# Hybrid state-space, recurrent, attention and MLP layer stack over 256 tokens

A Trainium2 kernel in raw Bass, and a series of changes to it. Each change is traced through the code, then its result is given.

The sync queue streams weight slabs from HBM into the four slots of RAW. ScalarE rounds each slab into WH and raises `hi_ready`; VectorE, for slots 0 to 2, and GpSimd, for slot 3, subtract to form the remainder WL and raise `lo_ready`, which also lets sync reload the slot. TensorE multiplies each block three times (high by high, high by low, low by high) into four rotating PSUM banks, and ScalarE and VectorE take the tiles out. Most intermediate activations live in one SBUF arena whose regions are reused from stage to stage, and attention scores, weights and outputs pass through the banks N4 to N7. Each engine has its own instruction stream, and explicit semaphore counts, fixed at build time or computed from `Fori` indices, order all of it.

## The inputs

The reference program's inputs, by name, type and shape:

~~~text
x: float32 [1, 256, 1024]
mix_pre_norm: float32 [1, 1024]
mix_post_norm: float32 [1, 1024]
w_in: float32 [1, 1024, 6672]
ssm_conv_w: float32 [1, 4, 1536]
ssm_conv_b: float32 [1, 1536]
ssm_dt_bias: float32 [1, 16]
ssm_a_log: float32 [1, 16]
ssm_d: float32 [1, 16]
ssm_norm: float32 [1, 1024]
w_proj_ssm: float32 [1, 1024, 1024]
lru_conv_w: float32 [1, 4, 1024]
lru_conv_b: float32 [1, 1024]
lru_wr: float32 [1, 16, 64, 64]
lru_br: float32 [1, 16, 64]
lru_wi: float32 [1, 16, 64, 64]
lru_bi: float32 [1, 16, 64]
lru_lambda: float32 [1, 1024]
w_proj_lru: float32 [1, 1024, 1024]
gate_b: float32 [1, 2, 1024]
w_out: float32 [1, 1024, 1024]
ffn_pre_norm: float32 [1, 1024]
ffn_post_norm: float32 [1, 1024]
w_ffn_up: float32 [1, 1024, 6144]
ffn_conv_w: float32 [1, 3, 6144]
ffn_conv_b: float32 [1, 6144]
w_ffn_down: float32 [1, 3072, 1024]
positions_2: int32 [1, 256]
norm_mix_2: float32 [2, 1024]
norm_mlp_2: float32 [2, 1024]
norm_final_2: float32 [1024]
w_in_ab_2: float32 [1, 1024, 3080]
b_forget_2: float32 [1, 8]
rel_bias_2: float32 [1, 8, 320]
w_out_ab_2: float32 [1, 1024, 1024]
w_in_cd_2: float32 [1, 1024, 2208]
q_norm_2: float32 [1, 384]
kv_norm_2: float32 [1, 256]
w_uq_2: float32 [1, 384, 768]
w_ukv_2: float32 [1, 256, 1024]
w_out_cd_2: float32 [1, 1024, 1024]
w_up_2: float32 [2, 1024, 4096]
w_down_2: float32 [2, 4096, 1024]
~~~

## The kernel

This version passes the check below. Parts that the changes do not touch are left out, as marked.

~~~python
import concourse.bass as bass
import numpy as np
from concourse import mybir
P = 128
T = 256
TB = T // P
D = 1024
KD = D // P
EPS = 1e-6
NEG = -1.0e30
CHUNK = 64
SSM_TILES = 8
XBC_TILES = 12
SSM_HEADS = 16
FFN_PAIRS = 24
MLP_TILES = 32
F_TILES = 16
HEADS = 8
N_REL = 320
Q_KT, KV_KT = 3, 2
R = 4
BLOCKS = 8
BANKS = 4
S3 = 3 * P
LAYERS = [
# ... lines 26 to 53 left out
FIRST, TILES, SLABS, LAST_UNIT = plan()
COUNT = {name: count for name, count, _ in LAYERS}
# ... lines 56 to 66 left out
COL, NCOL = columns()
TWO_PI = 6.283185307179586
TWO_PI_PARTS = (6.28125, 0.0019340515136718750, TWO_PI - 6.28125 - 0.0019340515136718750)
PI_DOWN = 3.1415925
ROUND = 12582912.0
NORMS = [
# ... lines 73 to 76 left out
NORM = {name: i for i, (name, _, _) in enumerate(NORMS)}
DIRECT = ("mix_pre", "ffn_pre", "mix2_0", "mlp2_0", "mlp2_1")
ADDS = [sum(n - 1 for name, n, _ in NORMS[:i] if name not in DIRECT) for i in range(len(NORMS) + 1)]
PARTS = [sum(n - 1 for name, n, _ in NORMS[:i] if name in DIRECT) for i in range(len(NORMS) + 1)]
SQ_SLOTS = 4
SQUARES = [sum(n for _, n, _ in NORMS[:i]) for i in range(len(NORMS) + 1)]
def build(nc, x_t, consts, positions, stream, lru_r, lru_i, rel, out_t):
    fp32, fp32r, bf16, i32 = mybir.dt.float32, mybir.dt.float32r, mybir.dt.bfloat16, mybir.dt.int32
    ALU, ACT = mybir.AluOpType, mybir.ActivationFunctionType
    sb = lambda name, *shape, dt=fp32: nc.alloc_sbuf_tensor(name, list(shape), dt)
    RAW = sb("weights_raw", P, R, BLOCKS * P)
    WH = sb("weights_hi", P, R, BLOCKS * P, dt=fp32r)
    WL = sb("weights_lo", P, R, BLOCKS * P, dt=fp32r)
    C = sb("consts", P, NCOL)
    X = sb("residual", P, KD, T)
    HH, HL = (sb(f"hidden_{part}", P, KD, T, dt=fp32r) for part in ("hi", "lo"))
    FH, FL = (sb(f"inner_{part}", P, F_TILES, T, dt=fp32r) for part in ("hi", "lo"))
    SQ = sb("squares", P, SQ_SLOTS, T)
    ACC = sb("square_sum", P, T)
    RS = sb("rstd", P, 3, T)
    A = sb("arena", P, 72, T)
# ... lines 98 to 106 left out
    S = sb("scores", P, 2, S3)
    M = sb("weights", P, 2, S3)
    PT = sb("weights_turned", P, 2, S3)
    ST = sb("stats", P, 2, 8)
    POS = sb("positions_sb", P, T, dt=i32)
    EPSC = sb("eps_column", P, 1)
    a = lambda lo, n: A[:, lo:lo + n, :]
    flat = lambda lo, n: A[:, lo:lo + n, :].rearrange("p a t -> p (a t)")
    XS, BC, XC, GATE, ZS, G = a(0, 8), a(8, 4), a(12, 8), a(20, 8), a(28, 8), a(36, 8)
    CBM = flat(8, 3).rearrange("p (g n) -> p g n", g=2)
    XDT = flat(44, 8).rearrange("p (b h d) -> p b h d", b=TB, d=64)
    YS, IG = a(52, 8), a(60, 8)
    TH, AG = XS, a(44, 8)
    MG = ZS
    Y = XC
    HT = a(68, 4)
    BLKR, BLKI = IG[:, :, 0:P], IG[:, :, P:T]
    CV = a(28, 4)
    SP = a(51, 5)
    Q, K = a(0, 8), a(8, 8)
    V = flat(16, 4).rearrange("p (b n) -> p b n", b=TB)
    Q2, K2 = a(20, 4), a(24, 4)
    V2 = flat(28, 4).rearrange("p (b n) -> p b n", b=TB)
    AQ, BK = a(32, 4), a(36, 4)
    CUM, NCUM = A[0:HEADS, 40, :], A[0:HEADS, 41, :]
    LAT = a(42, 5)
    KF, TQ, COS, SIN, KR, ANG = A[:, 47, :], A[:, 48, :], A[:, 49, :], A[:, 50, :], a(51, 2), a(20, 6)
    BIAS = flat(56, 12).rearrange("p (h n) -> p h n", n=S3)
    RT = a(0, 4)
    DT, ACS = sb("dt_steps", 16, T), sb("a_cumsum", 16, T)
    NEGA = sb("neg_a", 16, 1)
    COLS = sb("dt_columns", P, TB, 2, SSM_HEADS)
    LSP = sb("lru_softplus", P, 6, KD)
    HB = sb("half_biases", P, 32)
    NB = sb("neg_b_forget", HEADS, 1)
    bank = [nc.alloc_psum_tensor(f"bank{i}", [P, 512], fp32) for i in range(8)]
    N4, N5, N6, N7 = bank[4:]
    def sems(names):
        return [nc.alloc_semaphore(name) for name in names.split()]
    slab_in = [nc.alloc_semaphore(f"slab_in{s}") for s in range(R)]
# ... lines 147 to 151 left out
    lo_ready = [nc.alloc_semaphore(f"weights_lo_ready{s}") for s in range(R)]
# ... lines 153 to 174 left out
    def frees(layer, s):
        for n in range(COUNT[layer]):
            counts[s] = counts.get(s, 0) + 1
            FREE[FIRST[layer] + n] = (s, counts[s])
    def taken(layer, n=0):
        return FREE[FIRST[layer] + n][1]
# ... lines 181 to 190 left out
    for n in range(KD):
        FREE[FIRST["mix_out"] + n] = (squared, SQUARES[NORM["mix_post"]] + n + 1)
    def col(name, n=0, rows=slice(0, P)):
        return C[rows, COL[name] + n:COL[name] + n + 1]
    def col_n(name, n):
        return C[:, COL[name]:COL[name] + n]
    def dyn(i):
        return slice(i, i + 1) if isinstance(i, int) else bass.ds(i, 1)
    def tile_bank(layer, n):
        return bank[(FIRST[layer] + n) % BANKS]
    def unit_of(layer, n):
        return TILES[FIRST[layer] + n][1]
    def slab_of(layer, n):
        return TILES[FIRST[layer] + n][0][-1][0]
    def square_used(q):
# ... lines 206 to 210 left out
        return (ms_ready, i + 1) if k == n - 1 else (ms_part, PARTS[i] + k + 1)
    ALL_TABLES = 22
    block = nc.Block()
    with block:
        @block.sync
        def _(sp):
            for half in range(2):
                sp.dma_start(X[:, 4 * half:4 * half + 4, :], x_t[:, 4 * half:4 * half + 4, :]).then_inc(x_in[half], 16)
            sp.dma_start(C[:, :], consts).then_inc(consts_in, 16)
            for s in range(R):
                sp.dma_start(RAW[:, s, :], stream[s]).then_inc(slab_in[s], 16)
            turns = SLABS // R
            def reload(turn, s):
                sp.wait_ge(lo_ready[s], turn * 1)
                sp.dma_start(RAW[:, s, :], stream[turn * R + s]).then_inc(slab_in[s], 16)
            middle = (slab_of("k_fox", 0) + 2 * R) // R
            with sp.Fori(1, middle) as it:
                for s in range(R):
                    reload(it, s)
            for s in range(R):
                reload(middle, s)
                if s == 0:
                    sp.wait_ge(dtile_zero, 6)
                    sp.wait_ge(cum_ready, 4)
                for h in range(2 * s, 2 * s + 2):
                    row = 64 * (h % 2)
                    sp.dma_start(AQ[row + 1:row + 2, h // 2, :], CUM[h:h + 1, :]).then_inc(dtile_in, 16)
                    sp.dma_start(BK[row:row + 1, h // 2, :], NCUM[h:h + 1, :]).then_inc(dtile_in, 16)
            with sp.Fori(middle + 1, turns) as it:
                for s in range(R):
                    reload(it, s)
            for i in range(R * turns, SLABS):
                sp.wait_ge(lo_ready[i % R], i // R)
                sp.dma_start(RAW[:, i % R, :], stream[i]).then_inc(slab_in[i % R], 16)
            for k in range(KD):
                sp.wait_ge(out_ready, k + 1)
                sp.dma_start(out_t[:, k, :], Y[:, k, :]).then_inc(stored, 16)
            sp.wait_ge(stored, 16 * KD)
        @block.gpsimd
        def _(pool):
            pool.dma_start(POS[:, :], positions.to_broadcast([P, T])).then_inc(pos_in, 16)
            for tile, value in ((ones, 1.0), (EPSC, EPS)):
                pool.memset(tile[:, :], value).then_inc(tables, 1)
# ... lines 254 to 267 left out
            for tile, fill, base, row, colm in [(keep_incl, 0.0, 0, -1, 1), (keep_strict, 0.0, -1, -1, 1),
                                                (neg_strict, NEG, -1, -1, 1), (neg_causal, NEG, 0, 1, -1)]:
                for d in (0, 2):
                    part = tile[:, d * P:d * P + P]
                    pool.affine_select(out=part, in_=part, compare_op=ALU.is_ge, fill=fill, base=base,
                                       pattern=[[colm, P]], channel_multiplier=row).then_inc(tables, 1)
            for d in (0, 2):
                part = neg_chunk[:, d * P + CHUNK:d * P + P]
# ... lines 276 to 279 left out
            split = [R - 1]
            def split_slab(i, turn=0):
                pool.wait_ge(hi_ready, turn * R + (i + 1))
                pool.tensor_tensor(WL[:, R - 1, :], RAW[:, R - 1, :], WH[:, R - 1, :].bitcast(fp32), ALU.subtract).then_inc(lo_ready[R - 1], 1)
            def ahead(name, n):
                while split[0] < min(slab_of(name, n) + R, SLABS):
                    split_slab(split[0])
                    split[0] += R
            def through(name):
                turns = (min(slab_of(name, COUNT[name] - 1) + R, SLABS) - split[0] + R - 1) // R
                with pool.Fori(0, turns) as it:
                    split_slab(split[0], it)
                split[0] += R * turns
            through("proj_ssm")
            def recurrence_out(j):
                pool.wait_ge(scanned, j + 1)
                pool.tensor_tensor(GATE[:, j, :], XC[:, j, :], GATE[:, j, :], ALU.mult).then_inc(yb32, 1)
# ... lines 297 to 309 left out
            def post_add():
                for k in range(KD):
                    pool.wait_ge(y_normed, posts[0] + k + 1)
                    pool.tensor_tensor(X[:, k, :], X[:, k, :], Y[:, k, :], ALU.add).then_inc(x_ready, 1)
                posts[0] += KD
            posts = [0]
# ... lines 316 to 319 left out
                pool.wait_ge(bias_in, 16)
                pool.tensor_tensor(BIAS[:, h, :], BIAS[:, h, :], neg_chunk[:, :], ALU.add).then_inc(bias_ready, 1)
            through("ffn_up_a")
            pool.memset(AQ, 0.0).then_inc(dtile_zero, 1)
            ahead("ffn_down_a", 1)
            pool.memset(BK, 0.0).then_inc(dtile_zero, 1)
            ahead("ffn_down_a", 3)
            pool.wait_ge(dtile_zero, 2)
            pool.wait_ge(lo_ready[R - 1], split[0] // R)
            for base in (0, 64):
                pool.memset(AQ[base:base + 2], 1.0).then_inc(dtile_zero, 1)
                pool.memset(BK[base:base + 2], 1.0).then_inc(dtile_zero, 1)
            pool.wait_ge(dtile_zero, 6)
            through("ffn_down_b")
            post_add()
            through("mlp_down1b")
        @block.tensor
        def _(pe):
            def block_products(out, slot, blk, hi, lo, first, last, half=None):
                cols = slice(blk * P, blk * P + P)
                for n, (w, x) in enumerate(((WH, hi), (WH, lo), (WL, hi))):
                    w = w[:, slot, cols]
                    lhs, rhs = (w, x) if half is None else (x[:, half * P:half * P + P], w)
                    mm = pe.matmul(out, lhs, rhs, start=(first and n == 0), stop=(last and n == 2))
                return mm
            def dense_tile(t, hi, lo, token_major=False, ready=None):
# ... lines 346 to 351 left out
                for slab, blocks in pieces:
                    pe.wait_ge(lo_ready[slab % R], slab // R + 1)
                    for half in halves:
                        out = b[:, 0:T] if half is None else b[:, half * P:half * P + P]
# ... lines 356 to 361 left out
            def front(name, hi, lo, ready, count=3):
# ... lines 363 to 367 left out
                for k in range(KD):
                    pe.wait_ge(ready[0], ready[1] + k + 1)
                    for t in tiles:
                        slab, blocks = TILES[t][0][0]
                        if k == 0:
                            pe.wait_ge(lo_ready[slab % R], slab // R + 1)
                        mm = block_products(bank[t % BANKS][:, 0:T], slab % R, blocks[k][0], hi[:, k, :], lo[:, k, :], k == 0, k == KD - 1)
                        if k == KD - 1:
# ... lines 376 to 382 left out
            def loop_layer(name, hi, lo, per, ready=None):
# ... lines 384 to 393 left out
                with pe.Fori(1, COUNT[name] // per) as it:
                    for j in range(per):
                        pe.wait_ge(own, it * per + (first_taken + j - BANKS))
                        for s in range(slabs):
                            slab = s0 + j * slabs + s
                            pe.wait_ge(lo_ready[slab % R], it * (per * slabs // R) + (slab // R + 1))
                            for blk in range(BLOCKS):
                                k = s * BLOCKS + blk
# ... lines 402 to 530 left out
            def softmax_step(i, kind, n0, o0, q, k, v):
                if i < HEADS:
                    score_head(kind, n0 + i, i, q, k)
                if 1 <= i <= HEADS:
                    turn_head(n0 + i - 1)
                if 2 <= i <= HEADS + 1:
                    h = i - 2
                    weigh_head(o0 + h, h, v, PT[:, (n0 + h) % 2, :], pt_ready, n0 + h + 1)
            def softmax_over(name, ready, kind, n0, o0, q, k, v):
                score_head(kind, n0, 0, q, k)
                for i in range(HEADS + 2):
                    if i + 1 < HEADS:
                        score_head(kind, n0 + i + 1, i + 1, q, k)
                    if i < COUNT[name]:
                        dense_tile(FIRST[name] + i, FH, FL, ready=ready if i == 0 else None)
                    if 1 <= i <= HEADS:
                        turn_head(n0 + i - 1)
                    if 2 <= i:
                        h = i - 2
                        weigh_head(o0 + h, h, v, PT[:, (n0 + h) % 2, :], pt_ready, n0 + h + 1)
# ... lines 551 to 613 left out
        def _(act):
# ... lines 615 to 620 left out
            def ahead(name, n):
                while rounded[0] < min(slab_of(name, n) + R, SLABS):
                    round_slab(rounded[0])
                    rounded[0] += 1
# ... lines 625 to 633 left out
            def residual_square(name, k, count):
                act.wait_ge(x_ready, count)
                square(name, k, X[:, k, :])
            def round_next():
                round_slab(rounded[0])
                rounded[0] += 1
# ... lines 640 to 647 left out
            def softplus_exp(i, out, in_):
                act.wait_ge(sp_in, i + 1)
                act.activation(out, in_, ACT.Exp).then_inc(sp_exp, 1)
            def tile(name, n):
                act.wait_ge(unit, unit_of(name, n))
                return tile_bank(name, n)[:, 0:T]
# ... lines 654 to 667 left out
            def tap(name, n, out):
                act.activation(out, tile(name, n), ACT.Identity, bias=col(name + "_b", n),
                               scale=col(name + "_w", 4 * n + 3)).then_inc(conv0, 1)
            def silu(n):
                act.wait_ge(conv, n + 1)
                act.activation(A[:, n, :], A[:, n, :], ACT.Silu).then_inc(act_in, 1)
# ... lines 674 to 684 left out
            def decay(h):
                act.wait_ge(seg_ready, h + 1)
                act.activation(S[:, h % 2, :], S[:, h % 2, :], ACT.Exp).then_inc(decay_ready, 1)
# ... lines 688 to 696 left out
            def round_ya(k):
                act.wait_ge(yn_ready, k + 1)
                act.activation(FH[:, k, :], YS[:, k, :], ACT.Copy).then_inc(ya_hi, 1)
# ... lines 700 to 722 left out
            def round_yb(k):
                act.wait_ge(yb32, k + 1)
                act.activation(FH[:, KD + k, :], GATE[:, k, :], ACT.Copy).then_inc(yb_hi, 1)
# ... lines 726 to 737 left out
            def round_merged(k):
                act.wait_ge(mg32, k + 1)
                act.activation(FH[:, k, :], MG[:, k, :], ACT.Copy, scale=0.5).then_inc(mg_hi, 1)
# ... lines 741 to 756 left out
            c0 = taken("ffn_up_a")
            def ffn_turn(name, p0, it, first_turn, slab0):
                u0, turn = unit_of(name, 0), (0 if first_turn else it)
                for j in range(2):
                    p = it * 2 + (p0 + j)
                    for half in range(2):
                        at = p * 2 + half
                        round_slab(slab0 + 2 * j + half, turn, R)
                        act.wait_ge(unit, it * 4 + (u0 + 2 * j + half))
                        if half == 0 and not (first_turn and p0 == 0):
                            act.wait_ge(f_ready, p + (-1))
                        b = tile_bank(name, 2 * j + half)
                        act.activation(CV[:, 2 * j + half, :], b[:, 0:T], ACT.Identity,
                                       bias=C[:, dyn(at + COL["ffn_b"])], scale=C[:, dyn(at * 3 + (COL["ffn_w"] + 2))]).then_inc(conv0, 1)
                        if half == 0 and not (first_turn and j == 0):
                            act.wait_ge(f32_ready, p * 1)
                            act.activation(FH[:, dyn(it * 2 + (j - 1)), :], CV[:, 2 * ((j + 1) % 2), :], ACT.Copy).then_inc(f_hi, 1)
                    act.wait_ge(conv, p * 2 + c0)
                    act.activation(CV[:, 2 * j, :], CV[:, 2 * j, :], ACT.Gelu_apprx_tanh).then_inc(gelu_done, 1)
            def ffn_up(name, p0, following):
                slab0, turns = rounded[0], COUNT[name] // 4
                ffn_turn(name, p0, 0, True, slab0)
                with act.Fori(1, turns) as it:
                    ffn_turn(name, p0, it, False, slab0)
                rounded[0] += 4 * turns
                ahead(*following)
                act.wait_ge(f32_ready, p0 + 2 * turns)
                act.activation(FH[:, 2 * turns - 1, :], CV[:, 2, :], ACT.Copy).then_inc(f_hi, 1)
            ffn_up("ffn_up_a", 0, ("ffn_down_a", 0))
            for n in range(KD):
                ahead("ffn_down_a", n)
                act.activation(Y[:, n, :], tile("ffn_down_a", n), ACT.Copy).then_inc(evac, 1)
            ffn_up("ffn_up_b", F_TILES, ("ffn_down_b", 0))
            act.preload_act_table_set("sqrt_and_others")
# ... lines 791 to 800 left out
            def evac_tile(name, n, out, scale=1.0, rows=slice(0, P)):
                ahead(name, n)
                act.activation(out[rows, n, :], tile(name, n)[rows, :], ACT.Copy, scale=scale).then_inc(evac, 1)
            def evac_v(name, n, v):
                ahead(name, n)
                src = tile(name, n).rearrange("p (b n) -> p b n", b=TB)
                act.activation(v[:, :, n * P:n * P + P], src, ACT.Copy).then_inc(evac, 1)
            def out_pair(pair):
                act.wait_ge(pv_mm, 2 * pair + 2)
                act.activation(FH[:, pair % 8, :], N7[:, 0:T], ACT.Copy).then_inc(o_hi, 1)
            def softmax_step(i, n0, o0, scale):
                if i >= 4 and i % 2 == 0:
                    out_pair((o0 + i - 4) // 2)
                if i < HEADS:
                    n = n0 + i
                    act.wait_ge(s_bias, n + 1)
                    for qb, (lo, cols) in enumerate(((0, P), (P, T))):
                        act.activation(S[:, n % 2, lo:lo + cols], S[:, n % 2, lo:lo + cols], ACT.Exp,
                                       bias=ST[:, n % 2, 2 + qb:3 + qb], scale=scale,
                                       accum_out=ST[:, n % 2, 4 + qb:5 + qb]).then_inc(p_exp, 1)
                if 1 <= i <= HEADS:
                    n = n0 + i - 1
                    act.wait_ge(pt_mm, n + 1)
                    if n >= 2:
                        act.wait_ge(pv_mm, o0 + i - 2)
                    act.activation(PT[:, n % 2, :], N6[:, 0:S3], ACT.Copy).then_inc(pt_ready, 1)
            ahead("fa", 0)
            softplus_exp(2, SP[0:HEADS, 2, :], SP[0:HEADS, 1, :])
            for n in range(4):
                evac_tile("q_fox", n, Q, 0.125)
            for n in range(4):
                evac_tile("k_fox", n, K)
            for n in range(4):
                evac_v("v_fox", n, V)
            for n in range(4):
                evac_tile("q_chk", n, Q2, 0.125)
                softmax_step(n, 0, 0, 1.0)
            for n in range(4):
                evac_tile("k_chk", n, K2)
                softmax_step(n + 4, 0, 0, 1.0)
            for n in range(4):
                evac_v("v_chk", n, V2)
                if n < 3:
                    softmax_step(n + 8, 0, 0, 1.0)
            def softmax_over(name, n0, o0, scale):
                for i in range(HEADS + 3):
                    softmax_step(i, n0, o0, scale)
                    if i < COUNT[name]:
                        ahead(name, i)
            softmax_over("ab_out_a", 8, 8, 1.0)
            def residual_layer(name, norm, following=None):
                if norm:
                    act.preload_act_table_set("sqrt_and_others")
# ... lines 854 to 863 left out
            def mlp_up(name, f0):
                slab0, u0, e0 = rounded[0], unit_of(name, 0), taken(name)
                def relu(it, j, turn):
                    round_slab(slab0 + j, turn, R)
                    act.wait_ge(unit, it * 4 + (u0 + j))
                    act.wait_ge(f_ready, it * 4 + (f0 + j - 3))
                    act.activation(RT[:, j, :], tile_bank(name, j)[:, 0:T], ACT.Relu).then_inc(evac, 1)
                def round_square(it, j):
                    act.wait_ge(evac, it * 4 + (e0 + j))
                    act.activation(FH[:, dyn(it * 4 + j), :], RT[:, j % 4, :], ACT.Square).then_inc(f_hi, 1)
                with act.Fori(0, F_TILES // 4) as it:
                    for j in range(4):
                        relu(it, j, it)
                        round_square(it, j)
                rounded[0] += F_TILES
# ... lines 879 to 942 left out
        def _(dve):
            steps, split = [0], [0]
            stt, tt, ts = dve.scalar_tensor_tensor, dve.tensor_tensor, dve.tensor_scalar
            def link(ins):
                steps[0] += 1
                ins.then_inc(step, 1)
                dve.wait_ge(step, steps[0])
            def less(out, whole, part):
                return tt(out, whole, part.bitcast(fp32), ALU.subtract)
            def split_slab(i, turn=0, per=0):
                if i % R != R - 1:
                    dve.wait_ge(hi_ready, turn * per + (i + 1))
                    less(WL[:, i % R, :], RAW[:, i % R, :], WH[:, i % R, :]).then_inc(lo_ready[i % R], 1)
            def ahead(name, n):
                while split[0] < min(slab_of(name, n) + R, SLABS):
                    split_slab(split[0])
                    split[0] += 1
            def add_square(name, k):
                i = NORM[name]
                if k == 0 or name in DIRECT:
                    return
                sq = lambda n: SQ[:, (SQUARES[i] + n) % SQ_SLOTS, :]
                dve.wait_ge(squared, SQUARES[i] + k + 1)
                if k == 1:
                    if i:
                        dve.wait_ge(ms_ready, i)
                    tt(ACC[:, :], sq(0), sq(1), ALU.add).then_inc(added, 1)
                else:
                    dve.wait_ge(added, ADDS[i] + k - 1)
                    tt(ACC[:, :], ACC[:, :], sq(k), ALU.add).then_inc(added, 1)
            def rstd(name):
                i = NORM[name]
                dve.wait_ge(std_ready, i + 1)
                dve.reciprocal(RS[:, i % 3, :], RS[:, i % 3, :]).then_inc(rstd_ready, 1)
                dve.wait_ge(rstd_ready, i + 1)
                return RS[:, i % 3, :]
            def low_hidden(k, base, src):
                dve.wait_ge(h_hi, base + k + 1)
                less(HL[:, k, :], src[:, k % src.shape[1], :], HH[:, k, :]).then_inc(h_ready, 1)
            def split_next():
                split_slab(split[0])
                split[0] += 1
            def pre_norm(name, base, c=None, at=0, between=()):
                r = rstd(name)
                for k in range(KD):
                    stt(out=HT[:, k % 4, :], in0=X[:, k, :], scalar=col(c or name, at + k), in1=r, op0=ALU.mult, op1=ALU.mult).then_inc(h32, 1)
                    if k >= 1:
                        low_hidden(k - 1, base, HT)
                    if k in between:
                        split_next()
                low_hidden(KD - 1, base, HT)
            def softplus(part, i, v, src, bias, scale, t, out, s, bank_taken=None):
# ... lines 995 to 1011 left out
                if part == 2:
                    for n in (13, 11, 9, 7, 5, 3):
                        link(stt(out=p, in0=p, scalar=1 / n, in1=q, op0=ALU.add, op1=ALU.mult))
                    link(stt(out=p, in0=p, scalar=1.0, in1=e, op0=ALU.add, op1=ALU.mult))
                    stt(out=out, in0=p, scalar=2.0, in1=v, op0=ALU.mult, op1=ALU.add).then_inc(s, 1)
            split_slab(0)
            split[0] = 1
# ... lines 1019 to 1066 left out
            for n in range(KD):
# ... lines 1068 to 1072 left out
                if n == 1:
                    dve.wait_ge(cbt, 2)
                    for g in range(2):
                        tt(CBM[:, g, :], (N6, N7)[g][:, 0:S3], keep_incl[:, :], ALU.mult).then_inc(cbm_ready, 1)
                if n in (3, 5):
                    turned_xs((n - 3) // 2)
# ... lines 1079 to 1082 left out
            def decay_cb(h):
                dve.wait_ge(decay_ready, h + 1)
                if h >= 2:
                    dve.wait_ge(y_mm, h - 1)
                tt(M[:, h % 2, :], S[:, h % 2, :], CBM[:, h // 8, :], ALU.mult).then_inc(m_ready, 1)
            def skip(j):
                dve.wait_ge(y_mm, 2 * j + 2)
                stt(out=YS[:, j, :], in0=XS[:, j, :], scalar=col("skip", j), in1=(N6, N7)[j % 2][:, 0:T],
                    op0=ALU.mult, op1=ALU.add).then_inc(ys_ready, 1)
            def gate_y(j):
                dve.wait_ge(ys_ready, j + 1)
                dve.wait_ge(dve_take, taken("z", j))
                stt(out=YS[:, j, :], in0=YS[:, j, :], scalar=0.5, in1=ZS[:, j, :], op0=ALU.mult, op1=ALU.mult).then_inc(yg_ready, 1)
            for n in range(KD):
                ahead("lx", n)
# ... lines 1098 to 1102 left out
            for n in range(KD):
                ahead("z", n)
                dve.wait_ge(zs_ready, n + 1)
                stt(out=ZS[:, n, :], in0=ZS[:, n, :], scalar=1.0, in1=tile_bank("z", n)[:, 0:T], op0=ALU.add, op1=ALU.mult).then_inc(dve_take, 1)
                decay_args(8 + n)
                if n % 2 == 0:
# ... lines 1109 to 1112 left out
            def recurrence_in(j):
                dve.wait_ge(rg_ready, 2 * j + 2)
                stt(out=IG[:, j, :], in0=IG[:, j, :], scalar=1.0, in1=XC[:, j, :], op0=ALU.add, op1=ALU.mult).then_inc(ix_ready, 1)
            def low_ya(k):
                dve.wait_ge(ya_hi, k + 1)
                less(FL[:, k, :], YS[:, k, :], FH[:, k, :]).then_inc(ya_ready, 1)
            for n in range(KD):
# ... lines 1120 to 1126 left out
                if n in (4, 5):
                    r = rstd(("ssm0", "ssm1")[n - 4])
                    for k in range(4 * (n - 4), 4 * (n - 4) + 4):
                        stt(out=YS[:, k, :], in0=YS[:, k, :], scalar=col("ssm_norm", k), in1=r, op0=ALU.mult, op1=ALU.mult).then_inc(yn_ready, 1)
                if n >= 1:
                    recurrence_in(n - 1)
# ... lines 1133 to 1136 left out
            for n in range(KD):
# ... lines 1138 to 1140 left out
                dve.wait_ge(th_ready, n + 1)
                stt(out=TH[:, n, :], in0=HT[:, n % 4, :], scalar=1.0, in1=TH[:, n, :], op0=ALU.add, op1=ALU.mult).then_inc(m2_ready, 1)
                dve.wait_ge(unit, unit_of("proj_ssm", n))
                dve.wait_ge(evac, taken("g0", n))
                stt(out=MG[:, n, :], in0=G[:, n, :], scalar=1.0, in1=tile_bank("proj_ssm", n)[:, 0:T], op0=ALU.add, op1=ALU.mult).then_inc(dve_take, 1)
            def low_yb(k):
                dve.wait_ge(yb_hi, k + 1)
                less(FL[:, KD + k, :], GATE[:, k, :], FH[:, KD + k, :]).then_inc(yb_ready, 1)
            def recurrence(j):
                dve.wait_ge(bx_ready, j + 1)
                dve.tensor_tensor_scan(XC[:, j, :], AG[:, j, :], IG[:, j, :], 0.0, ALU.mult, ALU.add).then_inc(scanned, 1)
# ... lines 1152 to 1160 left out
            def low_merged(k):
                dve.wait_ge(mg_hi, k + 1)
                stt(out=FL[:, k, :], in0=MG[:, k, :], scalar=0.5, in1=FH[:, k, :].bitcast(fp32), op0=ALU.mult, op1=ALU.subtract).then_inc(mg_ready, 1)
            for n in range(KD):
                ahead("proj_lru", n)
                dve.wait_ge(unit, unit_of("proj_lru", n))
                dve.wait_ge(evac, taken("g1", n))
                stt(out=HT[:, n % 4, :], in0=G[:, n, :], scalar=1.0, in1=tile_bank("proj_lru", n)[:, 0:T], op0=ALU.add, op1=ALU.mult).then_inc(dve_take, 1)
                if n >= 1:
                    low_merged(n - 1)
            low_merged(KD - 1)
            def post_norm(name):
                r = rstd(name)
                for k in range(KD):
                    stt(out=Y[:, k, :], in0=Y[:, k, :], scalar=col(name, k), in1=r, op0=ALU.mult, op1=ALU.mult).then_inc(y_normed, 1)
            for n in range(KD):
                ahead("mix_out", n)
                add_square("mix_post", n)
            post_norm("mix_post")
            pre_norm("ffn_pre", 8)
            ahead("ffn_up_a", 0)
            first_start, first_conv = started[0], taken("ffn_up_a") - 1
            def low_inner(k, j, count):
                dve.wait_ge(f_hi, count)
                less(FL[:, dyn(k), :], CV[:, 2 * j, :], FH[:, dyn(k), :]).then_inc(f_ready, 1)
            def ffn_turn(name, p0, it, first_turn, slab0):
                turn = 0 if first_turn else it
                for j in range(2):
                    p = it * 2 + (p0 + j)
                    for half in range(2):
                        split_slab(slab0 + 2 * j + half, turn, R)
                        dve.wait_ge(conv0, p * 2 + (first_start + 1 + half))
                        b, out = tile_bank(name, 2 * j + half), CV[:, 2 * j + half, :]
                        for back in (1, 2):
                            last = stt(out=out[:, back:T], in0=b[:, 0:T - back], scalar=C[:, dyn((p * 2 + half) * 3 + (COL["ffn_w"] + 2 - back))],
                                       in1=out[:, back:T], op0=ALU.mult, op1=ALU.add)
                            if back == 1:
                                last.then_inc(tap_done, 1)
                                dve.wait_ge(tap_done, p * 2 + (half + 1))
                        last.then_inc(conv, 1)
                        if half == 0 and not (first_turn and j == 0):
                            low_inner(it * 2 + (j - 1), (j + 1) % 2, p * 1)
                    dve.wait_ge(gelu_done, p * 1 + 1)
                    dve.wait_ge(conv, p * 2 + (first_conv + 2))
                    tt(CV[:, 2 * j, :], CV[:, 2 * j, :], CV[:, 2 * j + 1, :], ALU.mult).then_inc(f32_ready, 1)
            def ffn_up(name, p0, following):
                slab0, turns = split[0], COUNT[name] // 4
                ffn_turn(name, p0, 0, True, slab0)
                with dve.Fori(1, turns) as it:
                    ffn_turn(name, p0, it, False, slab0)
                split[0] += 4 * turns
                ahead(*following)
                low_inner(2 * turns - 1, 1, p0 + 2 * turns)
            ffn_up("ffn_up_a", 0, ("ffn_down_a", 0))
            for n in range(KD):
                ahead("ffn_down_a", n)
            ffn_up("ffn_up_b", F_TILES, ("ffn_down_b", 0))
            for n in range(KD):
                ahead("ffn_down_b", n)
                dve.wait_ge(evac, taken("ffn_down_a", n))
                dve.wait_ge(unit, unit_of("ffn_down_b", n))
                tt(Y[:, n, :], Y[:, n, :], tile_bank("ffn_down_b", n)[:, 0:T], ALU.add).then_inc(y_sum, 1)
                add_square("ffn_post", n)
            post_norm("ffn_post")
            pre_norm("mix2_0", 16, "mix2")
            rows = slice(0, HEADS)
            ts(NB[:, :], col("b_forget", rows=rows), -1.0, None, ALU.mult).then_inc(cum_ready, 1)
            def forget_part(part):
                if part == 0:
                    dve.wait_ge(unit, unit_of("fa", 0))
                    dve.wait_ge(cum_ready, 1)
                softplus(part, 2, SP[rows, 0, :], tile_bank("fa", 0)[rows, 0:T], NB[:, :], -1.0,
                         [SP[rows, 1, :], SP[rows, 2, :], SP[rows, 3, :]], SP[rows, 4, :], cum_ready, 2)
                if part == 2:
                    dve.wait_ge(cum_ready, 2)
                    dve.tensor_tensor_scan(NCUM, ones[rows, :], SP[rows, 4, :], 0.0, ALU.mult, ALU.add).then_inc(cum_ready, 1)
                    dve.wait_ge(cum_ready, 3)
                    ts(CUM, NCUM, -1.0, None, ALU.mult).then_inc(cum_ready, 1)
            ahead("fa", 0)
            forget_part(0)
            def out_pair(pair):
                dve.wait_ge(o_hi, pair + 1)
                less(FL[:, pair % 8, :], N7[:, 0:T], FH[:, pair % 8, :]).then_inc(o_ready, 1)
            def scores_max(kind, i, n0, scale):
                n = n0 + i
                dve.wait_ge(s_mm, (n if kind != "mla" else n + HEADS) + 1)
                if kind == "chk":
                    dve.wait_ge(bias_ready, i + 1)
                if n >= 2:
                    dve.wait_ge(p_norm, n - 1)
                add = {"fox": neg_causal[:, :], "mla": neg_chunk[:, :], "chk": BIAS[:, i, :]}[kind]
                b = (N4, N5)[n % 2]
                for qb, (lo, cols) in enumerate(((0, P), (P, T))):
                    dve.tensor_tensor_reduce(out=S[:, n % 2, lo:lo + cols], in0=b[:, lo:lo + cols], in1=add[:, lo:lo + cols],
                                             scale=1.0, scalar=-3.0e38, op0=ALU.add, op1=ALU.max,
                                             accum_out=ST[:, n % 2, qb:qb + 1]).then_inc(s_max, 1)
                dve.wait_ge(s_max, 2 * (n + 1))
                ts(ST[:, n % 2, 2:4], ST[:, n % 2, 0:2], -scale, None, ALU.mult).then_inc(s_bias, 1)
            def normalised(n):
                dve.wait_ge(p_exp, 2 * (n + 1))
                if n >= 2:
                    dve.wait_ge(pt_mm, n - 1)
                link(dve.reciprocal(ST[:, n % 2, 6:8], ST[:, n % 2, 4:6]))
                ts(M[:, n % 2, 0:P], S[:, n % 2, 0:P], ST[:, n % 2, 6:7], None, ALU.mult)
                ts(M[:, n % 2, P:S3], S[:, n % 2, P:S3], ST[:, n % 2, 7:8], None, ALU.mult).then_inc(p_norm, 1)
            def softmax_step(kind, i, n0, o0, scale, norm_first):
                if norm_first and 1 <= i <= HEADS:
                    normalised(n0 + i - 1)
                if i < HEADS:
                    scores_max(kind, i, n0, scale)
                if not norm_first and 1 <= i <= HEADS:
                    normalised(n0 + i - 1)
                if i >= 4 and i % 2 == 0:
                    out_pair((o0 + i - 4) // 2)
            for name in ("q_fox", "k_fox", "v_fox"):
                for n in range(4):
                    ahead(name, n)
                    if name == "q_fox" and n in (1, 2):
                        forget_part(n)
            for m, name in enumerate(("q_chk", "k_chk", "v_chk")):
                for n in range(4):
                    ahead(name, n)
                    if 4 * m + n < HEADS + 3:
                        softmax_step("fox", 4 * m + n, 0, 0, 1.0, True)
            def add_tile(name, n):
                ahead(name, n)
                dve.wait_ge(unit, unit_of(name, n))
                tt(X[:, n, :], X[:, n, :], tile_bank(name, n)[:, 0:T], ALU.add).then_inc(x_ready, 1)
            def softmax_over(name, kind, n0, o0, scale):
                for i in range(HEADS + 3):
                    softmax_step(kind, i, n0, o0, scale, False)
                    if i < COUNT[name]:
                        add_tile(name, i)
            def add_residual(name, norm=None):
                for n in range(COUNT[name]):
                    if norm:
                        dve.wait_ge(x_ready, taken(name, n) - KD)
                    add_tile(name, n)
                    if norm and n >= 1:
                        add_square(norm, n - 1)
                if norm:
                    add_square(norm, COUNT[name] - 1)
            softmax_over("ab_out_a", "chk", 8, 8, 1.0)
            def mlp_up(name, f0):
                slab0 = split[0]
                with dve.Fori(0, F_TILES // 4) as it:
                    for j in range(4):
                        split_slab(slab0 + j, it, R)
                        dve.wait_ge(evac, it * 4 + (taken(name) + j))
                        dve.wait_ge(f_hi, it * 4 + (f0 + j + 1))
                        tt(RT[:, j, :], RT[:, j, :], RT[:, j, :], ALU.mult).then_inc(relu_done, 1)
                        dve.wait_ge(relu_done, it * 4 + (f0 - FFN_PAIRS + j + 1))
                        less(FL[:, dyn(it * 4 + j), :], RT[:, j, :], FH[:, dyn(it * 4 + j), :]).then_inc(f_ready, 1)
                split[0] += F_TILES
            add_residual("ab_out_b", "mlp2_0")
# ... lines 1316 to 1336 left out
            dve.wait_ge(sin_ready, 2)
            ts(SIN[hi, :], SIN[hi, :], col("rope_sign", rows=hi), None, ALU.mult).then_inc(trig_ready, 1)
            dve.memset(TQ[0:64, :], 1.0).then_inc(trig_ready, 1)
            dve.wait_ge(trig_ready, 2)
# ... lines 1341 to 1347 left out
            def latent(name, k0, n):
                r = rstd(name)
                for k in range(k0, k0 + n):
                    stt(out=LAT[:, k, :], in0=LAT[:, k, :], scalar=col(name, k - k0), in1=r, op0=ALU.mult, op1=ALU.mult).then_inc(h32, 1)
            for n in range(KV_KT):
                ahead("c_kv", n)
# ... lines 1354 to 1363 left out
            def stick_step(i):
                if 1 <= i <= HEADS:
                    h, b = i - 1, (N5, N6)[(i - 1) % 2]
                    dve.wait_ge(arg_mm, h + 1)
                    if h >= 2:
                        dve.wait_ge(pv_mm, 16 + h - 1)
                    tt(M[:, h % 2, :], b[:, 0:S3], neg_strict[:, :], ALU.add).then_inc(arg_ready, 1)
                if i < HEADS:
                    h, b, s = i, (N5, N6)[i % 2], S[:, i % 2, :]
                    dve.wait_ge(z_ln, h + 1)
                    stt(out=s, in0=b[:, 0:S3], scalar=0.0, in1=s, op0=ALU.max, op1=ALU.add).then_inc(lm_ready, 1)
                    dve.wait_ge(lm_ready, 2 * h + 1)
                    tt(s, s, keep_strict[:, :], ALU.mult).then_inc(lm_ready, 1)
                if i >= 4 and i % 2 == 0:
                    out_pair(8 + (i - 4) // 2)
# ... lines 1379 to 1383 left out
            for n in range(HEADS):
                ahead("q_mla", n)
                dve.wait_ge(unit, unit_of("q_mla", n))
                tt(Q[:, n, :], tile_bank("q_mla", n)[:, 0:T], TQ, ALU.mult).then_inc(dve_take, 1)
                stick_step(n + 2)
            stick_step(HEADS + 2)
# ... lines 1390 to 1407 left out
            for k in range(KD):
                stt(out=Y[:, k, :], in0=X[:, k, :], scalar=col("final", k), in1=r, op0=ALU.mult, op1=ALU.mult).then_inc(out_ready, 1)
def features(v):
    return np.asarray(v).reshape(-1, P).T
def blocks(w):
    k, n = w.shape
    return w.reshape(k // P, P, n // P, P).transpose(2, 0, 1, 3).reshape(-1, P, P)
def kernel(**given):
# ... lines 1416 to 1441 left out
    def mlp(l):
        return [ups[l][:, :n_in], downs[l][:n_in], ups[l][:, n_in:], downs[l][n_in:]]
# ... lines 1444 to 1451 left out
    consts = np.zeros((P, NCOL), f32)
    def put(name, v, row=0):
        consts[row:row + v.shape[0], COL[name]:COL[name] + v.shape[1]] = v
    def taps(w):
        return w.reshape(len(w), -1, P).transpose(2, 1, 0).reshape(P, -1)
# ... lines 1457 to 1483 left out
    put("inv_freq", np.tile(inv_freq, 4)[:, None], 64)
    put("rope_sign", np.tile(np.repeat(np.array([-1, 1], f32), half), 2)[:, None], 64)
# ... lines 1486 to 1494 left out
    aps = {n: nc.dram_tensor(f"in_{n}", v.shape, mybir.dt.from_np(v.dtype), kind="ExternalInput").ap() for n, v in arrays.items()}
    out = nc.dram_tensor("out_t", (P, KD, T), mybir.dt.float32, kind="ExternalOutput").ap()
# ... lines 1497 to 1501 left out
~~~

## The check

Each version is built for the chip and then run in the instruction-level simulator with its race detector on. The run must end, and the outputs must be finite and agree with the reference within bounds. A version can fail by a data race (a PSUM bank conflict among them), a semaphore race, a deadlock, NaN or inf, wrong values, a read of memory that it has not written, or a refusal by the build. The simulator fills memory that was never written with NaN and refuses most reads of bytes that still belong to an earlier tile.

## Change 1, to the kernel above

~~~diff
--- before.py
+++ after.py
@@ -220,25 +220,10 @@
             for s in range(R):
                 sp.dma_start(RAW[:, s, :], stream[s]).then_inc(slab_in[s], 16)
             turns = SLABS // R
-            def reload(turn, s):
-                sp.wait_ge(lo_ready[s], turn * 1)
-                sp.dma_start(RAW[:, s, :], stream[turn * R + s]).then_inc(slab_in[s], 16)
-            middle = (slab_of("k_fox", 0) + 2 * R) // R
-            with sp.Fori(1, middle) as it:
+            with sp.Fori(1, turns) as it:
                 for s in range(R):
-                    reload(it, s)
-            for s in range(R):
-                reload(middle, s)
-                if s == 0:
-                    sp.wait_ge(dtile_zero, 6)
-                    sp.wait_ge(cum_ready, 4)
-                for h in range(2 * s, 2 * s + 2):
-                    row = 64 * (h % 2)
-                    sp.dma_start(AQ[row + 1:row + 2, h // 2, :], CUM[h:h + 1, :]).then_inc(dtile_in, 16)
-                    sp.dma_start(BK[row:row + 1, h // 2, :], NCUM[h:h + 1, :]).then_inc(dtile_in, 16)
-            with sp.Fori(middle + 1, turns) as it:
-                for s in range(R):
-                    reload(it, s)
+                    sp.wait_ge(lo_ready[s], it * 1)
+                    sp.dma_start(RAW[:, s, :], stream[it * R + s]).then_inc(slab_in[s], 16)
             for i in range(R * turns, SLABS):
                 sp.wait_ge(lo_ready[i % R], i // R)
                 sp.dma_start(RAW[:, i % R, :], stream[i]).then_inc(slab_in[i % R], 16)
@@ -329,7 +314,6 @@
             for base in (0, 64):
                 pool.memset(AQ[base:base + 2], 1.0).then_inc(dtile_zero, 1)
                 pool.memset(BK[base:base + 2], 1.0).then_inc(dtile_zero, 1)
-            pool.wait_ge(dtile_zero, 6)
             through("ffn_down_b")
             post_add()
             through("mlp_down1b")
@@ -828,6 +812,12 @@
             softplus_exp(2, SP[0:HEADS, 2, :], SP[0:HEADS, 1, :])
             for n in range(4):
                 evac_tile("q_fox", n, Q, 0.125)
+            act.wait_ge(dtile_zero, 6)
+            act.wait_ge(cum_ready, 4)
+            for h in range(HEADS):
+                row = 64 * (h % 2)
+                act.dma_start(AQ[row + 1:row + 2, h // 2, :], CUM[h:h + 1, :]).then_inc(dtile_in, 16)
+                act.dma_start(BK[row:row + 1, h // 2, :], NCUM[h:h + 1, :]).then_inc(dtile_in, 16)
             for n in range(4):
                 evac_tile("k_fox", n, K)
             for n in range(4):
~~~

The AQ and BK row copies move from the sync queue to the scalar queue after the `q_fox` evacuations, the sync reloads become one loop, and GpSimd drops its own `dtile_zero` wait. Two things are to be checked: whether all AQ and BK memsets finish before the copies without `pool.wait_ge(dtile_zero, 6)`, and whether `cum_ready` reaches 4 without work ScalarE issues after its wait.

`dtile_zero` is raised by six GpSimd memsets: all of AQ, all of BK, and four of two partitions each at `base` 0 and 64. `act.wait_ge(dtile_zero, 6)` asks for all six, so the copies follow every memset. `cum_ready` takes four VectorE increments, the last behind `ahead("q_fox", 2)` and `softplus_exp(2, ...)`. ScalarE issues that exponential and `ahead("q_fox", 3)` before its wait, so 4 arrives.

The dropped wait also stood ahead of `through("ffn_down_b")`. The memset of `BK[base:base + 2]` at base 64 is now followed directly by `split_slab`, which waits only for ScalarE's `hi_ready` and subtracts into `WL[:, R - 1, :]` on 128 partitions.

The subtraction writes partitions 64-79 through core 4, which owns them by the GPSIMD page of the Trainium skill, and nothing in the code ties the two-partition memset to core 4. That page says a core starts its next instruction while others still write. ScalarE's wait holds ScalarE, not Pool. Two cores can then write within the same sixteen partitions together, with no wait between them: a data race.

Verdict: it fails with a data race.

Result: the version failed with a data race.

~~~text
RaceCondition: Serialization hazard (Pool instruction with Q7 core 0 writing SBUF partitions 64-79 then Pool instruction with Q7 core 4 writing SBUF partitions 64-79): the earlier instruction is Pool instruction #125 and engine Pool is only synchronized with Pool instructions through #121 when the current instruction issues; two Q7 cores both reading, or both writing, the same 16 SBUF partitions at the same time can corrupt data and hang the Pool engine (seen on trn2 hardware). Make the Pool engine wait for the earlier instruction's completion before it issues the current one.
Earlier instruction:
I-325 :  PL Memset out=[dt.float32@arena_set+1188864:[[18432, 2], [1, 1024]]] mode=Const constant=1065353216  update:S[dtile_zero]++1
Current instruction:
[cut]
~~~

## Change 2, to the kernel above

~~~diff
--- before.py
+++ after.py
@@ -220,25 +220,10 @@
             for s in range(R):
                 sp.dma_start(RAW[:, s, :], stream[s]).then_inc(slab_in[s], 16)
             turns = SLABS // R
-            def reload(turn, s):
-                sp.wait_ge(lo_ready[s], turn * 1)
-                sp.dma_start(RAW[:, s, :], stream[turn * R + s]).then_inc(slab_in[s], 16)
-            middle = (slab_of("k_fox", 0) + 2 * R) // R
-            with sp.Fori(1, middle) as it:
+            with sp.Fori(1, turns) as it:
                 for s in range(R):
-                    reload(it, s)
-            for s in range(R):
-                reload(middle, s)
-                if s == 0:
-                    sp.wait_ge(dtile_zero, 6)
-                    sp.wait_ge(cum_ready, 4)
-                for h in range(2 * s, 2 * s + 2):
-                    row = 64 * (h % 2)
-                    sp.dma_start(AQ[row + 1:row + 2, h // 2, :], CUM[h:h + 1, :]).then_inc(dtile_in, 16)
-                    sp.dma_start(BK[row:row + 1, h // 2, :], NCUM[h:h + 1, :]).then_inc(dtile_in, 16)
-            with sp.Fori(middle + 1, turns) as it:
-                for s in range(R):
-                    reload(it, s)
+                    sp.wait_ge(lo_ready[s], it * 1)
+                    sp.dma_start(RAW[:, s, :], stream[it * R + s]).then_inc(slab_in[s], 16)
             for i in range(R * turns, SLABS):
                 sp.wait_ge(lo_ready[i % R], i // R)
                 sp.dma_start(RAW[:, i % R, :], stream[i]).then_inc(slab_in[i % R], 16)
@@ -828,6 +813,12 @@
             softplus_exp(2, SP[0:HEADS, 2, :], SP[0:HEADS, 1, :])
             for n in range(4):
                 evac_tile("q_fox", n, Q, 0.125)
+            act.wait_ge(dtile_zero, 6)
+            act.wait_ge(cum_ready, 4)
+            for h in range(HEADS):
+                row = 64 * (h % 2)
+                act.dma_start(AQ[row + 1:row + 2, h // 2, :], CUM[h:h + 1, :]).then_inc(dtile_in, 16)
+                act.dma_start(BK[row:row + 1, h // 2, :], NCUM[h:h + 1, :]).then_inc(dtile_in, 16)
             for n in range(4):
                 evac_tile("k_fox", n, K)
             for n in range(4):
~~~

The AQ and BK row copies move from the sync queue to the scalar queue, between the `q_fox` and `k_fox` evacuations, and the sync reloads of RAW become one loop. Two things are to be checked: whether `dtile_zero` and `cum_ready` reach 6 and 4 without anything ScalarE issues after its waits, and whether those counts cover every write to AQ, BK, CUM and NCUM that the copies must follow.

`dtile_zero` gets six GpSimd increments: all of AQ, all of BK, then four memsets of two partitions. They stand behind splits up to `ahead("ffn_down_a", 3)`, slabs that ScalarE rounds in its own `ahead("ffn_down_a", n)` loop. `cum_ready` gets four VectorE increments, the last in `forget_part(2)`, behind `ahead("q_fox", 2)` and the exponential of `softplus_exp(2, ...)`. ScalarE has issued that exponential and, inside the `q_fox` evacuations, `ahead("q_fox", 3)` before it waits. The sync loop waits for `lo_ready[s]` alone, so loads go on. Both counts arrive.

The four small memsets follow `pool.wait_ge(dtile_zero, 2)`, so zeros land before ones, and a count of 6 leaves no memset of AQ or BK outstanding. The scan into NCUM brings `cum_ready` to 3; `ts(CUM, NCUM, ...)` waits for 3 and gives 4. Every copy therefore reads finished rows. Eight heads make 16 copies and 256 on `dtile_in`, equal to the removed 4 x 2 x 2. `pool.wait_ge(dtile_zero, 6)` still holds Pool's next full-width split behind the memsets.

Verdict: it passes the check.

Result: the version passed the check.

## Change 3, on top of change 2

~~~diff
--- before.py
+++ after.py
@@ -1261,8 +1261,8 @@
                     scores_max(kind, i, n0, scale)
                 if not norm_first and 1 <= i <= HEADS:
                     normalised(n0 + i - 1)
-                if i >= 4 and i % 2 == 0:
-                    out_pair((o0 + i - 4) // 2)
+                if i >= 3 and i % 2:
+                    out_pair((o0 + i - 3) // 2)
             for name in ("q_fox", "k_fox", "v_fox"):
                 for n in range(4):
                     ahead(name, n)
@@ -1271,18 +1271,18 @@
             for m, name in enumerate(("q_chk", "k_chk", "v_chk")):
                 for n in range(4):
                     ahead(name, n)
-                    if 4 * m + n < HEADS + 3:
+                    if 4 * m + n < HEADS + 2:
                         softmax_step("fox", 4 * m + n, 0, 0, 1.0, True)
             def add_tile(name, n):
                 ahead(name, n)
                 dve.wait_ge(unit, unit_of(name, n))
                 tt(X[:, n, :], X[:, n, :], tile_bank(name, n)[:, 0:T], ALU.add).then_inc(x_ready, 1)
             def softmax_over(name, kind, n0, o0, scale):
-                for i in range(HEADS + 3):
+                for i in range(HEADS + 2):
                     softmax_step(kind, i, n0, o0, scale, False)
                     if i < COUNT[name]:
                         add_tile(name, i)
-            def add_residual(name, norm=None):
+            def add_residual(name, norm=None, following=None):
                 for n in range(COUNT[name]):
                     if norm:
                         dve.wait_ge(x_ready, taken(name, n) - KD)
@@ -1291,6 +1291,8 @@
                         add_square(norm, n - 1)
                 if norm:
                     add_square(norm, COUNT[name] - 1)
+                if following:
+                    ahead(following, 0)
             softmax_over("ab_out_a", "chk", 8, 8, 1.0)
             def mlp_up(name, f0):
                 slab0 = split[0]
~~~

VectorE's `softmax_step` calls `out_pair` one step earlier, its softmax loops lose their last step, and `add_residual` gains an optional `following`. Two things are to be checked: whether ScalarE can raise `o_hi` for each pair using only what VectorE has released before that earlier wait, and whether the shortened loops still write every pair of FL and give every `o_ready` increment.

VectorE now waits for pair p of a run at the end of step i = 2p + 3. ScalarE raises that `o_hi` at the head of its step i + 1, once `pv_mm` covers head i - 2. To get there it needs `s_bias` of head i, `pt_mm` of head i - 1, and one tile's `ahead` or evacuation. VectorE's step i runs `scores_max` of head i and `normalised` of head i - 1 before `out_pair`, under either `norm_first`. TensorE weighs head i - 2 from the PT that ScalarE copied in step i - 1. VectorE's preceding `ahead` has split its slots up to slab `slab_of(name, n) + R - 1`, R - 1 = 3 past its tile, which covers ScalarE's next one, and GpSimd splits slot 3 on `hi_ready` alone. Nothing from VectorE's step i + 1 is needed.

Steps 3, 5, 7 and 9 give pairs `o0` / 2 + 0 to 3, and both bounds, `HEADS + 2` = 10, reach step 9. Scores end at step 7 and `normalised` at step 8, so step 10 held only an `out_pair`. Each run keeps four FL writes and four `o_ready` increments. `following` defaults to None, so `add_residual("ab_out_b", "mlp2_0")` issues what it did.

Verdict: it passes the check.

Result: the version passed the check.
